# A change to a kernel

A Trainium2 kernel in Tile. Each change is traced through the code before it is run; then its result is given, and at the end why.

## The inputs

From the reference program:

~~~python
D_MODEL = 1024
BATCH = 1
SEQ = 2048
DEPTH = 1
DEC_BATCH = 8
DEC_SEQ = 8
PAST_LEN = 16384
PAGE_SIZE = 128
D_MIX = 2 * D_MODEL
W_POOL = D_MIX // 2
W_LRU = D_MIX - W_POOL
POOL_WINDOWS = (2, 4, 8, 16)
N_POOL_GROUPS = 4
POOL_GROUP = W_POOL // N_POOL_GROUPS
POOL_BUF = 15
LRU_HEADS = 8
LRU_HEAD_DIM = W_LRU // LRU_HEADS
CONV_WIDTH = 4
CONV_BUF = CONV_WIDTH - 1
LRU_C = 8.0
NORM_EPS = 1e-6
D_IN = 2 * W_POOL + 2 * W_LRU
kernel_name = "hymba_pool_rglru_decoder_step"
_drawn_inputs = setup_inputs
def setup_inputs(seed: int = 0) -> dict:
    key = jax.random.key(seed)
    ks = jax.random.split(key, 20)
    f32 = jnp.float32
    a0 = jax.random.uniform(ks[15], (DEPTH, W_LRU), f32, 0.9, 0.999)
    a_base = a0 ** (1.0 / LRU_C)
    return {
        "x_prompt": jax.random.normal(ks[0], (BATCH, SEQ, D_MODEL), f32),
        "x_sample": jax.random.normal(ks[1], (DEC_BATCH, DEC_SEQ, D_MODEL), f32),
        "state_pool": jax.random.normal(ks[2], (DEPTH, DEC_BATCH, POOL_BUF, W_POOL), f32),
        "state_conv": jax.random.normal(ks[3], (DEPTH, DEC_BATCH, CONV_BUF, W_LRU), f32),
        "state_lru": 0.5 * jax.random.normal(ks[4], (DEPTH, DEC_BATCH, W_LRU), f32),
        "norm_pre": 1.0 + 0.1 * jax.random.normal(ks[5], (DEPTH, D_MODEL), f32),
        "norm_post": 1.0 + 0.1 * jax.random.normal(ks[6], (DEPTH, D_MODEL), f32),
        "w_in": jax.random.normal(ks[7], (DEPTH, D_MODEL, D_IN), f32) * D_MODEL ** -0.5,
        "pool_w": jax.random.normal(ks[8], (DEPTH, N_POOL_GROUPS, POOL_GROUP, POOL_GROUP), f32) * POOL_GROUP ** -0.5,
        "pool_scale": 1.0 + 0.1 * jax.random.normal(ks[9], (DEPTH, W_POOL), f32),
        "conv_w": jax.random.normal(ks[10], (DEPTH, CONV_WIDTH, W_LRU), f32) * CONV_WIDTH ** -0.5,
        "conv_b": 0.02 * jax.random.normal(ks[11], (DEPTH, W_LRU), f32),
        "lru_wa": jax.random.normal(ks[12], (DEPTH, LRU_HEADS, LRU_HEAD_DIM, LRU_HEAD_DIM), f32) * LRU_HEAD_DIM ** -0.5,
        "lru_ba": 0.02 * jax.random.normal(ks[13], (DEPTH, W_LRU), f32),
        "lru_wx": jax.random.normal(ks[14], (DEPTH, LRU_HEADS, LRU_HEAD_DIM, LRU_HEAD_DIM), f32) * LRU_HEAD_DIM ** -0.5,
        "lru_bx": 0.02 * jax.random.normal(ks[16], (DEPTH, W_LRU), f32),
        "lru_lam": jnp.log(a_base) - jnp.log1p(-a_base),
        "w_out": jax.random.normal(ks[17], (DEPTH, D_MIX, D_MODEL), f32) * D_MIX ** -0.5,
    }
def setup_inputs(seed=0):
    import zlib
    import numpy as np
    out = dict(_drawn_inputs(seed))
    spreads = {}
    factors = {'lru_ba': 8.0, 'lru_bx': 7.673}
    for name, (base, spread) in spreads.items():
        noise = np.random.default_rng([zlib.crc32(name.encode()), seed]).standard_normal(out[name].shape)
        drawn = base * np.exp(spread * noise) if base else spread * noise
        out[name] = __import__('jax').numpy.asarray(drawn.astype(out[name].dtype))
    for name, factor in factors.items():
        out[name] = (out[name] * factor).astype(out[name].dtype)
    return out
~~~

## The kernel

This version passes the check below. Parts that the changes do not touch are left out, as marked.

~~~python
import math
from contextlib import ExitStack
import numpy as np
import concourse.bass as bass
import concourse.tile as tile
from concourse import mybir
from concourse._compat import with_exitstack
F32 = mybir.dt.float32
F32R = mybir.dt.float32r
I32 = mybir.dt.int32
AF = mybir.ActivationFunctionType
ALU = mybir.AluOpType
P = 128
D = 1024
KT = D // P
T_P = 2048
N_S, S_S = 8, 8
T_ALL = T_P + N_S * S_S
CW = 426
CHUNKS = [(s, min(s + CW, T_ALL)) for s in range(0, T_ALL, CW)]
NCH = len(CHUNKS)
LAST = NCH - 1
XO = 16
XR = [(s - (XO if e == T_ALL else 0), e) for s, e in CHUNKS]
assert all(b - a <= CW for a, b in XR)
PW = T_P - CHUNKS[LAST][0]
PB = 15
CB = 3
SP_ST = PB + S_S
SC_ST = CB + S_S
W_LRU_LAST = PW + N_S * SC_ST
TW = max(PB + CW, W_LRU_LAST, 512)
EW = max(PB + CW, PB + PW + N_S * SP_ST, 512)
NG = 4
WINDOWS = (2, 4, 8, 16)
NH = 8
NBLK = 16
EPS = 1e-6
LOG2E = 1.4426950408889634
LN2_HI = 0.693359375
LN2_LO = -2.12194440e-4
ROUND = 12582912.0
PIECE = 512
C_SCALE, C_CW, C_CB, C_BA, C_BX, C_LAM, C_NP = 0, 8, 40, 48, 56, 64, 72
N_PAR = 80
WIN_LATE = (3,)
T3, T1, T2, T4 = range(4)
# ... lines 48 to 54 stand in the diff
N_FILL = 2
R_AT = 7
N_TT = (T_ALL + P - 1) // P
@with_exitstack
def hymba_kernel(
    ctx: ExitStack,
    tc: tile.TileContext,
# ... lines 62 to 67 stand in the diff
    w_out: bass.AP,
    par: bass.AP,
    norm_post: bass.AP,
    st_pool: bass.AP,
    st_conv: bass.AP,
    st_lru: bass.AP,
    y: bass.AP,
    o_pool: bass.AP,
    o_conv: bass.AP,
    o_lru: bass.AP,
):
    nc = tc.nc
    sb = ctx.enter_context(tc.tile_pool(name="sb", bufs=1))
    ps = ctx.enter_context(tc.tile_pool(name="ps", bufs=4, space=bass.MemoryType.PSUM))
    def t_tile(name, dtype=F32):
        return sb.tile([P, TW], dtype, tag="t", bufs=T_BUFS, name=name)
    def e_tile(name):
        return sb.tile([P, EW], F32, tag="e", bufs=E_BUFS, name=name)
    def raw_tile(name):
        return sb.tile([P, 512], F32, tag="raw", bufs=RAW_BUFS, name=name)
    def half_tile(name, dtype=F32R):
        return sb.tile([P, 2, 4 * P], dtype, tag="whl", bufs=8, name=name)
    def z_psum(name):
        return ps.tile([P, 512], F32, tag="z", bufs=4, name=name)
    def s_psum(name):
        return ps.tile([P, 512], F32, tag="s", bufs=4, name=name)
    def split(hi, lo, src, hi_eng, lo_eng):
        if hi_eng is nc.scalar:
            hi_eng.copy(out=hi, in_=src)
        else:
            hi_eng.tensor_copy(out=hi, in_=src)
        lo_eng.tensor_tensor(out=lo, in0=src, in1=hi.bitcast(F32), op=ALU.subtract)
    nc.scalar.preload_act_table_set("natural_log_exp_and_others")
    parT = sb.tile([P, N_PAR], F32, name="parT")
    def col(base, i):
        return parT[:, base + i:base + i + 1]
    ones = sb.tile([P, P], F32, name="ones")
    nc.vector.memset(ones, 1.0)
    epsT = sb.tile([P, 2], F32, name="epsT")
# ... lines 107 to 116 stand in the diff
    lam4 = sb.tile([P, NH], F32, name="lam4")
    def softplus4():
        lam = parT[:, C_LAM:C_LAM + NH]
        V = nc.vector
        s8 = sb.tile([P, 6, NH], F32, name="s8")
        n8 = sb.tile([P, NH], I32, name="n8")
        z, n, r, q, e, m = (s8[:, i, :] for i in range(6))
        V.tensor_scalar(out=m, in0=lam, scalar1=-1.0, scalar2=0.0, op0=ALU.mult, op1=ALU.max)
        V.scalar_tensor_tensor(out=z, in0=lam, scalar=-1.0, in1=lam, op0=ALU.mult, op1=ALU.max)
        V.tensor_scalar(out=n, in0=z, scalar1=LOG2E, scalar2=126.0, op0=ALU.mult, op1=ALU.min)
        V.tensor_scalar(out=n, in0=n, scalar1=ROUND, scalar2=-ROUND, op0=ALU.add, op1=ALU.add)
        V.scalar_tensor_tensor(out=r, in0=n, scalar=LN2_HI, in1=z, op0=ALU.mult, op1=ALU.subtract)
        V.scalar_tensor_tensor(out=r, in0=n, scalar=LN2_LO, in1=r, op0=ALU.mult, op1=ALU.add)
        V.tensor_scalar(out=r, in0=r, scalar1=-1.0, scalar2=None, op0=ALU.max)
        V.tensor_scalar(out=q, in0=r, scalar1=1.0 / math.factorial(8), scalar2=None, op0=ALU.mult)
        for i in range(7, 0, -1):
            V.scalar_tensor_tensor(out=q, in0=q, scalar=1.0 / math.factorial(i), in1=r, op0=ALU.add, op1=ALU.mult)
        V.tensor_scalar(out=n, in0=n, scalar1=-1.0, scalar2=127.0, op0=ALU.mult, op1=ALU.add)
        V.tensor_copy(out=n8, in_=n)
        V.tensor_scalar(out=n8, in0=n8, scalar1=23, scalar2=None, op0=ALU.logical_shift_left)
        V.scalar_tensor_tensor(out=e, in0=q, scalar=1.0, in1=n8.bitcast(F32), op0=ALU.add, op1=ALU.mult)
        V.tensor_scalar(out=q, in0=e, scalar1=2.0, scalar2=None, op0=ALU.add)
        V.reciprocal(out=q, in_=q)
        V.tensor_tensor(out=e, in0=e, in1=q, op=ALU.mult)
        V.tensor_tensor(out=r, in0=e, in1=e, op=ALU.mult)
        V.tensor_scalar(out=q, in0=r, scalar1=1.0 / 15, scalar2=None, op0=ALU.mult)
        for i in range(6, 0, -1):
            V.scalar_tensor_tensor(out=q, in0=q, scalar=1.0 / (2 * i + 1), in1=r, op0=ALU.add, op1=ALU.mult)
        V.scalar_tensor_tensor(out=q, in0=q, scalar=1.0, in1=e, op0=ALU.add, op1=ALU.mult)
        V.scalar_tensor_tensor(out=q, in0=q, scalar=2.0, in1=m, op0=ALU.mult, op1=ALU.add)
        V.tensor_scalar(out=lam4, in0=q, scalar1=4.0, scalar2=None, op0=ALU.mult)
    mixed = tc.dram_tile([P, NBLK, T_ALL], F32, name="mixed")
    def load_w(blk):
        t = []
        for h in range(2):
            r = raw_tile(f"wr{blk}_{h}")
            nc.sync.dma_start(out=r, in_=w_in[blk, :, 512 * h:512 * (h + 1)])
            t.append(half_tile(f"w{blk}_{h}"))
            split(t[h][:, 0, :], t[h][:, 1, :], r, nc.scalar, nc.gpsimd)
        return t
    def load_small(src, n, name):
        r = raw_tile(name + "r")
        nc.sync.dma_start(out=r[:, :n], in_=src)
        return split_small(r, n, name)
    def split_small(r, n, name):
        t = sb.tile([P, 2, 512], F32R, tag="sw", bufs=1, name=name)
        split(t[:, 0, :n], t[:, 1, :n], r[:, :n], nc.scalar, nc.gpsimd)
        return t
    wtd = tc.dram_tile([P, 4, KT, PIECE], F32, name="wtd")
    s2d = tc.dram_tile([P, N_PAIR, 2, PIECE], F32, name="s2d")
    def tp_tile(name):
        return sb.tile([P, 512], F32, tag="tp", bufs=4, name=name)
    def half_slot(name, dtype):
        return sb.tile([P, KT * CW], dtype, tag="xn", bufs=2 * NCH, name=name)
    xn = [None] * NCH
    xraw = [None] * NCH
    def load_x(c, k0, k1):
        lo, hi = XR[c]
        W = hi - lo
        if xraw[c] is None:
            xraw[c] = half_slot(f"xr{c}", F32)
        dst = xraw[c][:, k0 * W:k1 * W].rearrange("p (k t) -> p k t", t=W)
        return nc.sync.dma_start(out=dst, in_=xt[:, k0:k1, lo:hi])
    def x_part(c, k):
        lo, hi = XR[c]
        W = hi - lo
        if xraw[c] is not None:
            return xraw[c][:, k * W:(k + 1) * W]
        t = raw_tile(f"x{c}_{k}")[:, :W]
        nc.sync.dma_start(out=t, in_=xt[:, k, lo:hi])
# ... lines 187 to 192 stand in the diff
        t = tok_box[i] = slot[:hi - lo, pos * D:(pos + 1) * D]
        nc.sync.dma_start(out=t, in_=x[lo:hi, :])
    def tok_square(i):
        t = tok_box[i]
        nc.scalar.activation(out=t, in_=t, func=AF.Square, accum_out=tok[:t.shape[0], 0, i:i + 1])
    def tok_rsqrt(i0, i1):
        V = nc.vector
        ms, u, r = (tok[:, i, i0:i1] for i in range(3))
        V.tensor_scalar(out=ms, in0=ms, scalar1=1.0 / D, scalar2=EPS, op0=ALU.mult, op1=ALU.add)
        nc.scalar.activation(out=r, in_=ms, func=AF.Ln)
        nc.scalar.activation(out=r, in_=r, func=AF.Exp, scale=-0.5)
# ... lines 204 to 227 stand in the diff
        if xn[c] is None:
            xn[c] = half_slot(f"xh{c}", F32R), half_slot(f"xl{c}", F32R)
        los = []
        def lo():
            if los:
                p, src = los.pop(0)
                lo_part(c, p, src, lo_engs[p.start // W * len(lo_engs) // KT])
        for k in range(KT):
            src = x_part(c, k)
            last = nc.vector.scalar_tensor_tensor(
                out=src, in0=src, scalar=col(C_NP, k), in1=r, op0=ALU.mult, op1=ALU.mult)
            n = 1 if xraw[c] is None or (c == 1 and k < 2) else 2
            if n == 1 or k % 2:
                k0 = k + 1 - n
                if n == 2:
                    src = xraw[c][:, k0 * W:(k + 1) * W]
                p = slice(k0 * W, (k + 1) * W)
                nc.scalar.copy(out=xn[c][0][:, p], in_=src)
                lo()
                los.append((p, src))
# ... lines 248 to 254 stand in the diff
        eng.tensor_tensor(out=xn[c][1][:, p], in0=src, in1=xn[c][0][:, p].bitcast(F32), op=ALU.subtract)
    def w_k(w, k):
        if len(w) == 2:
            return (w[k // 4][:, i, (k % 4) * P:(k % 4 + 1) * P] for i in range(2))
        o = k % 2 * 256 + w[4] * P
        return (w[k // 2][:, i, o:o + P] for i in range(2))
    def z_k(out, w, c, k, ext=False):
        W = XR[c][1] - XR[c][0]
        o = 0 if ext or c < LAST else XO
        wh, wl = w_k(w, k)
        xh, xl = (xn[c][i][:, k * W + o:(k + 1) * W] for i in range(2))
        nc.tensor.matmul(out, lhsT=wh, rhs=xh, start=(k == 0), stop=False)
        nc.tensor.matmul(out, lhsT=wh, rhs=xl, start=False, stop=False)
        nc.tensor.matmul(out, lhsT=wl, rhs=xh, start=False, stop=(k == KT - 1))
    def z_matmul(w, c, name, ext=False):
        lo, hi = XR[c] if ext else CHUNKS[c]
        out = z_psum(name)[:, :hi - lo]
        for k in range(KT):
            z_k(out, w, c, k, ext)
        return out
    def mm3(out, terms):
        n = len(terms)
        for i, (wh, wl, ah, al) in enumerate(terms):
# ... lines 278 to 282 left out
    def hist_tile(name):
        return sb.tile([P, 16], F32, tag="hist", bufs=4, name=name)
    def pool_evac(blk, j, c, Z, hist, rs):
        E = e_tile(f"e{blk}_{c}")
        W = CHUNKS[c][1] - CHUNKS[c][0]
        if c == 0:
            nc.gpsimd.memset(E[:, 0:PB], 0.0)
        elif hist is not None:
            nc.gpsimd.tensor_copy(out=E[:, 0:PB], in_=hist[:, :PB])
        if rs is not None:
            nc.vector.tensor_tensor(out=E[:, PB:PB + W], in0=Z, in1=rs, op=ALU.mult)
        elif c < LAST:
            nc.scalar.copy(out=E[:, PB:PB + W], in_=Z)
        else:
            if hist is None:
                nc.scalar.copy(out=E[:, 0:PB + PW], in_=Z[:, XO - PB:XO + PW])
                Z = Z[:, XO:]
            else:
                nc.scalar.copy(out=E[:, PB:PB + PW], in_=Z[:, :PW])
            nc.scalar.copy(
                out=seq8(E, PB + PW, SP_ST, PB, S_S),
                in_=Z[:, PW:].rearrange("p (s t) -> p s t", t=S_S),
            )
            sp = sb.tile([P, N_S, PB], F32, tag="sp", bufs=2, name=f"sp{blk}")
# ... lines 307 to 313 left out
    def pool_window(blk, g, c, E):
# ... lines 315 to 318 left out
        while sh < w:
            dst = (t_tile if g == 0 and c < LAST else e_tile)(f"s{blk}_{c}_{sh}")
            last = 2 * sh == w
            first = PB if last else 2 * sh - 1
# ... lines 323 to 328 left out
        W = CHUNKS[c][1] - CHUNKS[c][0]
        if c < LAST:
            nc.vector.scalar_tensor_tensor(
                out=d[:, :W], in0=S[:, PB:PB + W], scalar=1.0 / w, in1=E[:, PB:PB + W],
                op0=ALU.mult, op1=ALU.subtract)
        else:
            nc.vector.scalar_tensor_tensor(
                out=d[:, :PW], in0=S[:, PB:PB + PW], scalar=1.0 / w, in1=E[:, PB:PB + PW],
                op0=ALU.mult, op1=ALU.subtract)
            nc.vector.scalar_tensor_tensor(
                out=d[:, PW:W].rearrange("p (s t) -> p s t", t=S_S),
                in0=seq8(S, PB + PW, SP_ST, PB, S_S), scalar=1.0 / w,
                in1=seq8(E, PB + PW, SP_ST, PB, S_S), op0=ALU.mult, op1=ALU.subtract)
            op = sb.tile([P, N_S + 1, PB], F32, tag="op", bufs=1, name=f"op{blk}")
# ... lines 343 to 345 left out
        if c == 0:
            f = t_tile(f"df{blk}")
            nc.vector.tensor_tensor(out=f[:, :w - 1], in0=S[:, PB:PB + w - 1], in1=rcnt[:, :w - 1], op=ALU.mult)
            nc.vector.tensor_tensor(out=d[:, :w - 1], in0=f[:, :w - 1], in1=E[:, PB:PB + w - 1], op=ALU.subtract)
# ... lines 350 to 356 left out
    def pool_mm(g, c, ds, sgs, pw):
        Ys = []
        for j in range(2):
            Y = s_psum(f"y{2 * g + j}_{c}")[:, :CHUNKS[c][1] - CHUNKS[c][0]]
            mm3(Y, [
                (pw[:, 0, 256 * k + P * j:256 * k + P * (j + 1)], pw[:, 1, 256 * k + P * j:256 * k + P * (j + 1)],
# ... lines 363 to 366 left out
        lo, hi = CHUNKS[c]
# ... lines 368 to 372 left out
    def load_pw(g):
        return load_small(pool_w[g], 512, f"pw{g}")
    def fold_load(g, q):
        r = raw_tile(f"wt{g}_{q}")
        nc.sync.dma_start(out=r, in_=w_pt[g, q])
        h = sb.tile([P, EW], F32R, tag="e", bufs=E_BUFS, name=f"wth{g}_{q}")[:, :512]
        l = sb.tile([P, 512], F32R, tag="raw", bufs=RAW_BUFS, name=f"wtl{g}_{q}")
        split(h, l, r, nc.scalar, nc.gpsimd)
        return h, l
    def fold_mm(g, q, hr, pw):
        F = s_psum(f"f{g}_{q}")
        for kk in range(2):
            o = [256 * i + P * kk for i in range(2)]
            mm3(F[:, 256 * kk:256 * (kk + 1)], [
                (hr[0][:, o[i]:o[i] + P], hr[1][:, o[i]:o[i] + P],
                 pw[:, 0, 256 * i:256 * (i + 1)], pw[:, 1, 256 * i:256 * (i + 1)]) for i in range(2)])
        t = wA[q]
        split(t[:, 0, :], t[:, 1, :], F, nc.scalar, nc.vector)
    def fold_q(g, q, pw):
        fold_mm(g, q, fold_load(g, q), pw)
    def w_combos():
        for k in range(KT):
            r = {}
            for i, j in ((0, 0), (1, 1), (0, 1), (1, 0)):
                r[i, j] = tp_tile(f"wo{k}_{i}{j}")
                nc.sync.dma_start(
                    out=r[i, j], in_=w_out[(8 * i + k) * P:(8 * i + k + 1) * P, PIECE * j:PIECE * (j + 1)])
            def sub(j, o, a, b):
                nc.vector.tensor_tensor(out=o, in0=a, in1=b, op=ALU.subtract)
# ... lines 402 to 410 left out
    def load_in(t, blk):
        for h in range(2):
            r = raw_tile(f"wr{blk}_{h}")
            nc.sync.dma_start(out=r, in_=w_in[blk, :, 512 * h:512 * (h + 1)])
            split(t[h][:, 0, :], t[h][:, 1, :], r, nc.scalar, nc.gpsimd)
    def pool_direct(g, c, ds, sgs):
        lo, hi = CHUNKS[c]
# ... lines 418 to 422 left out
    def pool_tail(g, c, ds, sgs, pw):
        pool_out(g, c, sgs, pool_mm(g, c, ds, sgs, pw))
    def conv_stage(b, c, U, hist):
        W = CHUNKS[c][1] - CHUNKS[c][0]
        E = e_tile(f"u{b}_{c}")
        n = W if c < LAST else W_LRU_LAST
        if c < LAST:
            nc.scalar.copy(out=E[:, CB:CB + W], in_=U)
        else:
            nc.scalar.copy(out=E[:, CB:CB + PW], in_=U[:, :PW])
            nc.scalar.copy(
# ... lines 434 to 443 left out
        nc.scalar.activation(
            out=xs, in_=U if c < LAST else E[:, CB:CB + n], func=AF.Identity,
            scale=col(C_CW + 8 * CB, b), bias=col(C_CB, b))
# ... lines 447 to 464 left out
    def gate_matmuls(b, c, xh, xl):
        lw = lws[:, :, 256 * (b % 2):256 * (b % 2) + 256]
        n = xh.shape[-1]
        R = s_psum(f"r{b}_{c}")[:, :n]
        I = s_psum(f"i{b}_{c}")[:, :n]
        mm3(R, [(lw[:, 0, 0:P], lw[:, 1, 0:P], xh, xl)])
        mm3(I, [(lw[:, 0, P:2 * P], lw[:, 1, P:2 * P], xh, xl)])
        return R, I
    def lru_gates(b, c, xs, R, I):
        n = xs.shape[-1]
        rv = half_tile(f"rv{b}_{c}", F32)
        r, v = rv[:, 0, :n], rv[:, 1, :n]
        gi = t_tile(f"tg{b}_{c}")[:, :n]
        nc.scalar.activation(out=r, in_=R, func=AF.Sigmoid, bias=col(C_BA, b))
        nc.scalar.activation(out=gi, in_=I, func=AF.Sigmoid, bias=col(C_BX, b))
        nc.scalar.activation(out=r, in_=r, func=AF.Tanh, scale=lam4[:, b:b + 1])
        nc.scalar.activation(out=v, in_=r, func=AF.Identity, bias=ones[:, 0:1])
        nc.gpsimd.tensor_tensor(out=gi, in0=gi, in1=xs, op=ALU.mult)
        return r, gi, v
    def lru_scan(b, c, r, gi, v, prev_h):
# ... lines 485 to 488 left out
        nc.scalar.activation(out=v, in_=v, func=AF.Identity, scale=2.0, bias=neg1)
# ... lines 490 to 494 left out
            out=h, data0=v, data1=gi, initial=0.0 if c == 0 else prev_h, op0=ALU.mult, op1=ALU.add)
        nh = None
        if c < LAST:
            nh = hist_tile(f"hh{b}_{c}")[:, 0:1]
            nc.gpsimd.tensor_copy(out=nh, in_=h[:, CW - 1:CW])
        return h, nh
    def lru_out(b, c, h, sg):
        lo, hi = CHUNKS[c]
        W = hi - lo
        if c < LAST:
            nc.gpsimd.tensor_tensor(out=sg, in0=sg, in1=h, op=ALU.mult)
        else:
            nc.gpsimd.tensor_copy(out=ol[:, b, 0:1], in_=h[:, PW - 1:PW])
            nc.gpsimd.tensor_copy(
                out=ol[:, b, 1:].rearrange("p (s t) -> p s t", t=1), in_=seq8(h, PW, SC_ST, SC_ST - 1, 1))
            nc.gpsimd.tensor_tensor(out=sg[:, :PW], in0=sg[:, :PW], in1=h[:, :PW], op=ALU.mult)
            s3 = sg[:, PW:W].rearrange("p (s t) -> p s t", t=S_S)
            nc.gpsimd.tensor_tensor(out=s3, in0=s3, in1=seq8(h, PW, SC_ST, CB, S_S), op=ALU.mult)
    def lru_store(s):
        b, c = STEPS[s]
# ... lines 515 to 534 stand in the diff
        p = slice(k * CW, (k + 1) * CW)
        V.scalar_tensor_tensor(out=xn[0][1][:, p], in0=x_part(0, k), scalar=col(C_NP, k),
                               in1=xn[0][0][:, p].bitcast(F32), op0=ALU.mult, op1=ALU.subtract)
    xn[0] = half_slot("xh0", F32R), half_slot("xl0", F32R)
    slots = [half_slot(f"tok{i}", F32) for i in range(3)]
    r0 = sb.tile([P, LATE], F32, tag="late", bufs=1, name="r0")[:, :CW]
# ... lines 541 to 625 stand in the diff
            R0 = r_rows(0)
            A.copy(out=r0, in_=R0)
            for j in range(2):
                E, prevE0[j] = pool_evac(j, j, 0, Z0[j], None, r0)
                Es.append(E)
            for j in range(2):
                V.tensor_tensor(out=sgs0[j], in0=Z0[2 + j], in1=r0, op=ALU.mult)
        pend = (0, 0, ds0, sgs0, pw0)
        todo_silu = [(sg, sg) for sg in sgs0]
        prev = prevE0
        LO_ENGS = {2: [V], 3: [V, G, V, G], 4: [V, G]}
        for c in range(1, NCH):
            n = c + 1 if c < LAST else None
            W = CHUNKS[c][1] - CHUNKS[c][0]
            Z = [(s_psum if c == 1 else z_psum)(f"v{j}_{c}")[:, :W] for j in range(2)]
            E, ds, sgs = [None, None], [], []
            def evac(j):
                E[j], prev[j] = pool_evac(j, j, c, Z[j], prev[j], None)
            def gate(j, at=None, then=None, ps_tile=z_psum):
                Zg = ps_tile(f"g{j}_{c}")[:, :W]
# ... lines 646 to 652 stand in the diff
                for sg, Zg in todo_silu:
                    A.activation(out=sg, in_=Zg, func=AF.Silu)
# ... lines 655 to 670 stand in the diff
                Zg.append(gate(1, R2_AT, lambda: r2.append(r_rows(2))))
# ... lines 672 to 678 stand in the diff
                silus()
# ... lines 680 to 700 stand in the diff
            pool_out(0, c - 1, pend[3], Ys)
            if c == LAST:
                Ys = pool_mm(0, c, ds, sgs, pw0)
                pw = load_pw(1)
                hr = [fold_load(1, 0)]
            if c > 1:
# ... lines 707 to 713 stand in the diff
                fold_mm(1, 0, hr[0], pw)
                pool_out(0, c, sgs, Ys)
            pend = (0, c, ds, sgs, pw0)
    for q in range(1, 4):
        fold_q(1, q, pw)
    for j in range(2):
        load_in(wB[2 * j:2 * j + 2], 10 + j)
    combos = w_combos()
    for g in range(1, NG):
        prevE = [None, None]
        for c in range(NCH):
            with tc.issue_after(stores[-1].ins):
                for _ in range(3):
                    next(combos, None)
            W = CHUNKS[c][1] - CHUNKS[c][0]
            ds, sgs = [], []
            def values():
                for j in range(2):
                    blk = 2 * g + j
                    Z = z_matmul(wA[2 * j:2 * j + 2] if c == LAST else wA + [j], c, f"v{blk}_{c}", c == LAST)
                    if c == LAST and g + 1 == NG:
# ... lines 735 to 742 stand in the diff
                        load_in(wB[2 * j:2 * j + 2], blk + 10)
                    sg = t_tile(f"sg{blk}_{c}")[:, :W]
                    nc.scalar.activation(out=sg, in_=Z, func=AF.Silu)
                    sgs.append(sg)
# ... lines 747 to 755 stand in the diff
                values()
                if c == LAST - 1:
                    for j in range(2):
                        load_in(wA[2 * j:2 * j + 2], 2 * g + j)
                gate_blocks()
            if c < LAST:
                pool_direct(g, c, ds, sgs)
            pend = (g, c, ds, sgs, pw)
    wu, wgl = wv
    late = sb.tile([P, LATE], F32, tag="late", bufs=1, name="late")
    stc = late[:, 0:192].rearrange("p (b s t) -> p b s t", b=NH, t=CB)
    stl = late[:, 192:256].rearrange("p (b s) -> p b s", b=NH)
    oc = late[:, 256:472].rearrange("p (b t) -> p b t", b=NH)
    ol = late[:, 472:544].rearrange("p (b t) -> p b t", b=NH)
    with tc.issue_after(stores[-1].ins):
        nc.sync.dma_start(out=stc, in_=st_conv)
        nc.sync.dma_start(out=stl, in_=st_lru)
    with tc.issue_after(last.ins):
        softplus4()
    TILES = [(s, min(s + P, T_ALL)) for s in range(0, T_ALL, P)]
    SHORT = len(TILES) - 1
    def w_job(blk, h, box):
        def load():
            r = raw_tile(f"wr{blk}_{h}")
            nc.sync.dma_start(out=r, in_=w_in[blk, :, 512 * h:512 * (h + 1)])
            return r
        def work(r, lo_eng):
            t = half_tile(f"w{blk}_{h}")
# ... lines 784 to 786 left out
    def gate_w_job(b):
        def load():
            r = raw_tile(f"lw{b}")[:, :256]
            nc.sync.dma_start(out=r, in_=lru_w[b])
# ... lines 791 to 797 left out
    for b in range(NH):
        js = [[], [], [], [], []]
        if b == 0:
            js[0].append(gate_w_job(0))
        if b + 1 < NH:
            js[0].append(gate_w_job(b + 1))
            js[1].append(w_job(17 + b, 0, w_box))
            js[2].append(w_job(17 + b, 1, w_box))
            js[4] += [w_job(25 + b, h, w_box) for h in range(2)]
        for c in range(NCH):
            jobs[b, c] = js[c]
    def run_jobs(js, engs):
        rs = [j[0]() for j in js]
        for i, (j, r) in enumerate(zip(js, rs)):
            j[1](r, engs[i % len(engs)])
    wslots, acc_t = {}, []
    def region(r, k, i):
        p = r * KT + k
        if p // PER_SLOT not in wslots:
            wslots[p // PER_SLOT] = half_slot(f"ws{p // PER_SLOT}", F32R)
# ... lines 818 to 821 left out
    def w_load(j, k):
        n_wld[0] += 1
        r = stage(f"w{j}_{k}", n_wld[0] % 2)
        if j in W_SRC:
            i, h = W_SRC[j]
            src = w_out[(8 * i + k) * P:(8 * i + k + 1) * P, PIECE * h:PIECE * (h + 1)]
# ... lines 828 to 836 left out
    def acc(i):
        while len(acc_t) <= i:
            j = len(acc_t)
            if j < 2 * ACC_SLOT:
                if j % ACC_SLOT == 0:
                    acc_slot[0] = half_slot(f"ac{j}", F32)
# ... lines 843 to 847 left out
    ACC_SLOT = KT * CW // PIECE
    acc_slot = [None]
    def stage(name, e):
        return (raw_tile, tp_tile)[e](name)
    def load_a(i, q, e):
        lo, hi = TILES[i]
# ... lines 854 to 857 left out
    def fg_tile(name, dtype=F32R):
        return sb.tile([P, 2, 512], dtype, tag="fg", bufs=1, name=name)
    def split_a(name, src, lo_eng=None, tile_fn=None):
        t = (tile_fn or half_tile)(name)
        split(t[:, 0, :], t[:, 1, :], src, nc.scalar, lo_eng or nc.vector)
        return t
    def tt(out, a, b, op=ALU.subtract, eng=None):
        (eng or nc.vector).tensor_tensor(out=out, in0=a, in1=b, op=op)
    def product(bank, a, r, start, stop, c0=0, c1=PIECE):
        for k in range(KT):
# ... lines 868 to 872 left out
            nc.tensor.matmul(out, lhsT=al, rhs=wh, start=False, stop=stop and k == KT - 1)
    def product_short(bank, a, r):
        for k in range(KT):
            ah = a[k // 4][:, (k % 4) * P:(k % 4 + 1) * P]
            for i in range(2):
                nc.tensor.matmul(bank, lhsT=ah, rhs=region(r, k, i), start=(k == 0 and i == 0),
                                 stop=(k == KT - 1 and i == 1))
    A = {}
# ... lines 881 to 888 left out
    def prep_11(g, tile_fn=None):
        A["p1", g] = [split_a(f"a11_{g}_{e}", raws["a", g][e], None, tile_fn if e == 0 else None) for e in range(2)]
    def load_s3(g):
        raws["b", g] = [[load_a(2 * g + i, 0, e) for i in range(2)] for e in range(2)]
    def prep_s3(g):
        A["p7", g] = []
        for e in range(2):
            r11, r21 = raws["b", g][e]
            tt(r21, r11, r21)
            A["p7", g].append(split_a(f"s3_{g}_{e}", r21))
    def p1_mm(g):
        bank["a", g] = new_bank(f"p1_{g}")
        product(bank["a", g], A["p1", g], 0, True, True)
    def p1_out(g):
        nc.scalar.copy(out=acc(g), in_=bank["a", g])
# ... lines 904 to 906 left out
    def p7(g):
        b = new_bank(f"p7_{g}")
        product(b, A["p7", g], 1, True, True)
        tt(acc(N_PAIR + g), b, acc(g), ALU.add)
    def short_a(q):
        lo, hi = TILES[SHORT]
# ... lines 913 to 927 left out
    def prep_s2(g):
        A["p6", g] = []
        for e in range(2):
# ... lines 931 to 933 left out
            A["p6", g].append(split_a(f"s2_{g}_{e}", x1))
            nc.sync.dma_start(out=s2d[:, g, e, :], in_=x1)
    def prep_22(g):
        A["p4", g] = [split_a(f"a22_{g}_{e}", rr["z", g][e]) for e in range(2)]
    def prep_s1(g):
        A["p5", g] = [split_a(f"s1_{g}_{e}", rr["y", g][e]) for e in range(2)]
    def p6(g):
        b = new_bank(f"p6_{g}")
        product(b, A["p6", g], 2, True, True)
        tt(acc(2 * N_PAIR + g % 2), b, acc(g), ALU.add)
        tt(acc(N_PAIR + g), b, acc(N_PAIR + g), ALU.add)
    def p4(g):
        b = bank["c", g] = new_bank(f"p4_{g}")
        product(b, A["p4", g], 1, True, True)
        tt(acc(2 * N_PAIR + 2 + g % 2), b, acc(N_PAIR + g), ALU.add)
    def stats(i, n=P):
        return sb.tile([P, 8], F32, tag="st", bufs=3, name=f"st{i}")[:n]
    def load_res(i):
        lo, hi = TILES[i]
# ... lines 953 to 960 left out
    def rsqrt_cols(st, n_sq):
        V = nc.vector
        ms, r, u = st[:, 5:6], st[:, 6:7], st[:, 7:8]
        V.tensor_scalar(out=ms, in0=st[:, 0:1], scalar1=1.0 / D, scalar2=EPS, op0=ALU.mult, op1=ALU.add)
# ... lines 965 to 967 left out
        V.tensor_scalar(out=u, in0=ms, scalar1=-0.5, scalar2=None, op0=ALU.mult)
        V.reciprocal(out=r, in_=r)
        V.tensor_scalar(out=u, in0=u, scalar1=r, scalar2=r, op0=ALU.mult, op1=ALU.mult)
        V.tensor_scalar(out=r, in0=u, scalar1=1.5, scalar2=r, op0=ALU.add, op1=ALU.mult)
        return r
    def finish(i, os, r, xs):
        lo, hi = TILES[i]
# ... lines 975 to 981 left out
    def p5(g):
        b = new_bank(f"p5_{g}")
        product(b, A["p5", g], 0, True, True)
# ... lines 985 to 1001 left out
    def prep_12(g):
        A["p2", g] = [split_a(f"a12_{g}_{e}", rr["w", g][e]) for e in range(2)]
    def prep_s4(g):
        A["p3", g] = []
        for e in range(2):
            s2 = rr["s", g][e]
            tt(s2, rr["w", g][e], s2)
            A["p3", g].append(split_a(f"s4_{g}_{e}", s2))
    R21, R22 = 2, 1
    def p2(g):
        b = bank["d", g] = new_bank(f"p2_{g}")
        product(b, A["p2", g], R21, True, True)
        tt(acc(g), b, acc(g), ALU.add)
    def p3(g):
        b = bank["e", g] = new_bank(f"p3_{g}")
        product(b, A["p3", g], R22, True, True)
# ... lines 1018 to 1025 left out
    def p3_last(g):
        V = nc.vector
        i = 2 * g
        lo, hi = TILES[i]
# ... lines 1030 to 1035 left out
        ys = [raw_tile(f"y{i}_{h}") for h in range(2)]
# ... lines 1037 to 1040 left out
        for h, a in enumerate(halves):
            product(bs[h], A["p3", g], R22, True, True, a.start, a.stop)
        for h, a in enumerate(halves):
# ... lines 1044 to 1054 left out
    def short_1():
# ... lines 1056 to 1058 left out
        nc.scalar.copy(out=S_["fg"][:, 0, :], in_=b)
# ... lines 1060 to 1070 left out
        lo, hi = TILES[SHORT]
# ... lines 1072 to 1084 left out
    held = []
# ... lines 1086 to 1106 left out
    def gate_sg(s):
        b, c = STEPS[s]
        W = CHUNKS[c][1] - CHUNKS[c][0]
        sg = t_tile(f"lsg{b}_{c}")[:, :W]
        nc.scalar.activation(out=sg, in_=S[s]["G"], func=AF.Sigmoid)
        S[s]["sg"] = sg
    def gate_sg_mul(s):
        nc.vector.tensor_tensor(out=S[s]["sg"], in0=S[s]["sg"], in1=S[s]["G"], op=ALU.mult)
# ... lines 1115 to 1117 left out
    def gates(s):
        b, c = STEPS[s]
        t = S[s]
        R, I = gate_matmuls(b, c, *t["x"])
        t["rgv"] = lru_gates(b, c, t["xs"], R, I)
    lws = None
    V, G = nc.vector, nc.gpsimd
# ... lines 1125 to 1127 left out
    with tc.manual_schedule():
        for s, (b, c) in enumerate(STEPS):
            t = S[s] = {}
            last_b = b == NH - 1
            js = jobs[b, c]
            jr = [j[0]() for j in js]
# ... lines 1134 to 1136 left out
            if s == 0:
                pool_tail(*pend)
                lws = sb.tile([P, 2, 512], F32R, tag="sw", bufs=1, name="lws")
# ... lines 1140 to 1157 left out
            t["G"] = z_matmul(w_box[24 + b], c, f"lg{b}_{c}")
            for j, r in zip(js, jr):
# ... lines 1160 to 1206 left out
    gp = sb.tile([P, D], F32, tag="sw", bufs=1, name="gp")
# ... lines 1208 to 1235 left out
    for i, (n, g) in enumerate(order):
# ... lines 1237 to 1259 left out
            S_["a2"] = short_a(1)
        elif (n, g) == ("p6", N_PAIR - 1):
            load_region(2, "b21", 0, 8)
        elif (n, g) == ("p4", N_PAIR - 1):
            load_region(1, "b22", 0, 8)
        elif (n, g) == ("p3", 0):
            short_3(0)
            short_3(1)
            short_out()
T_BUFS = 9
RAW_BUFS = 4
E_BUFS = 4
_OUTS = [
    ((T_ALL, D), "float32"),
    ((8, P, N_S + 1, PB), "float32"),
    ((P, NH, (N_S + 1) * CB), "float32"),
    ((P, NH, N_S + 1), "float32"),
]
def _lay_out(inp):
    f = {k: np.asarray(v) for k, v in inp.items()}
# ... lines 1280 to 1285 stand in the diff
    def cols(v):
        return v.reshape(-1, P).T
    par = np.concatenate(
        [cols(f["pool_scale"][0]), cols(f["conv_w"][0].reshape(-1)), cols(f["conv_b"][0]), cols(f["lru_ba"][0]),
         cols(f["lru_bx"][0]), cols(f["lru_lam"][0]), cols(f["norm_pre"][0])], axis=1)
    norm_post = np.broadcast_to(f["norm_post"][0], (P, D))
# ... lines 1292 to 1298 stand in the diff
    from concourse.bass_utils import run_bass_kernel_spmd as _run
    nc = _bacc.Bacc("TRN2", target_bir_lowering=False, num_devices=1,
                      dynamic_dma_scratch_size=1024)
    arrays, args = {}, []
    for name, a in _lay_out(inputs).items():
        a = np.ascontiguousarray(a)
        arrays[f"in_{name}"] = a
        args.append(nc.dram_tensor(f"in_{name}", a.shape, mybir.dt.from_np(a.dtype), kind="ExternalInput").ap())
    for i, (shape, dtype) in enumerate(_OUTS):
        args.append(nc.dram_tensor(f"out_{i}", shape, mybir.dt.from_np(np.dtype(dtype)), kind="ExternalOutput").ap())
    with tile.TileContext(nc, schedule_with_timeline_sim=True) as tc:
        hymba_kernel(tc, *args)
    r = _run(nc, [arrays], core_ids=[0]).results[0]
    y, op, oc, ol = (r[f"out_{i}"] for i in range(len(_OUTS)))
    y_p = y[:T_P].reshape(1, T_P, D)
    y_s = y[T_P:].reshape(N_S, S_S, D)
    op = op.transpose(2, 3, 0, 1).reshape(N_S + 1, PB, D)
    oc = oc.reshape(P, NH, N_S + 1, CB).transpose(2, 3, 1, 0).reshape(N_S + 1, CB, D)
    ol = ol.transpose(2, 1, 0).reshape(N_S + 1, D)
    c = np.ascontiguousarray
    return (c(y_p), c(y_s), c(op[None, :1]), c(oc[None, :1]), c(ol[None, :1]),
            c(op[None, 1:]), c(oc[None, 1:]), c(ol[None, 1:]))
~~~

## The check

Each version is built for the chip and then run in the instruction-level simulator with its race detector on. The run must end, and the outputs must be finite and agree with the reference within bounds. A version can fail by a data race, a semaphore race, a deadlock, NaN or inf, wrong values, a read of memory that it has not written, or a refusal by the build. The simulator fills memory that was never written with NaN and refuses most reads of bytes that still belong to an earlier tile. Tile gives a tile its slot at its first write; tiles of one tag take their slots in the order in which the code first writes them, while other ready work may be reordered; a deadlock over slots is found when the kernel is built.

## Change 1, to the kernel above

~~~diff
--- before.py
+++ after.py
@@ -48,7 +48,7 @@
 PER_SLOT = KT * CW // (2 * PIECE)
 N_PAIR = T_P // (2 * P)
 LATE = 544
-R1_AT = 5
+R1_AT = 13
 R0_AT = 2
 R2_AT = 4
 N_WARM = 8
@@ -62,6 +62,7 @@
     xt: bass.AP,
     x: bass.AP,
     w_in: bass.AP,
+    w_pair: bass.AP,
     w_pt: bass.AP,
     pool_w: bass.AP,
     lru_w: bass.AP,
@@ -107,10 +108,12 @@
     nc.vector.memset(epsT[:, 0:1], EPS)
     nc.vector.memset(epsT[:, 1:2], -1.0)
     epsT, neg1 = epsT[:, 0:1], epsT[:, 1:2]
-    ident = sb.tile([P, P], F32, name="ident")
-    nc.gpsimd.memset(ident, 1.0)
-    nc.gpsimd.affine_select(out=ident, in_=ident, pattern=[[-1, P]], compare_op=ALU.is_equal, fill=0.0,
+    ident = sb.tile([P, P], F32R, name="ident")
+    eye = sb.tile([P, P], F32, tag="sw", bufs=1, name="eye")
+    nc.gpsimd.memset(eye, 1.0)
+    nc.gpsimd.affine_select(out=eye, in_=eye, pattern=[[-1, P]], compare_op=ALU.is_equal, fill=0.0,
                             base=0, channel_multiplier=1)
+    nc.vector.tensor_copy(out=ident, in_=eye)
     rcnt = sb.tile([P, PB], F32, name="rcnt")
     for i in range(PB):
         nc.gpsimd.memset(rcnt[:, i:i + 1], 1.0 / (i + 1))
@@ -187,6 +190,7 @@
         return t
     tok = sb.tile([P, 3, N_TT], F32, name="tok")
     nc.vector.memset(tok, 1.0)
+    rs = sb.tile([P, 2, N_TT], F32R, name="rs")
     tok_box = {}
     def load_tok(i, slot, pos):
         lo, hi = i * P, min((i + 1) * P, T_ALL)
@@ -204,24 +208,20 @@
         V.tensor_tensor(out=u, in0=ms, in1=r, op=ALU.mult)
         V.scalar_tensor_tensor(out=u, in0=u, scalar=-0.5, in1=r, op0=ALU.mult, op1=ALU.mult)
         V.scalar_tensor_tensor(out=r, in0=u, scalar=1.5, in1=r, op0=ALU.add, op1=ALU.mult)
-    diags = {}
+        V.tensor_copy(out=rs[:, 0, i0:i1], in_=r)
+        V.tensor_tensor(out=rs[:, 1, i0:i1], in0=r, in1=rs[:, 0, i0:i1].bitcast(F32), op=ALU.subtract)
     def r_parts(c):
         lo, hi = XR[c]
         for i in range(lo // P, (hi - 1) // P + 1):
             n = min(P, T_ALL - i * P)
             yield i, n, max(lo, i * P), min(hi, i * P + n)
-    def r_diag(c):
-        lo = XR[c][0]
-        dg = diags[c] = tp_tile(f"dg{c}")
-        for i, n, a, b in r_parts(c):
-            nc.scalar.activation(out=dg[:n, a - lo:b - lo], in_=ident[:n, a - i * P:b - i * P], func=AF.Copy,
-                                 scale=tok[:n, 2, i:i + 1])
     def r_rows(c):
         lo, hi = XR[c]
         R = s_psum(f"r{c}")[:, :hi - lo]
         for i, n, a, b in r_parts(c):
-            nc.tensor.matmul(R[:, a - lo:b - lo], lhsT=ones[:n, :], rhs=diags[c][:n, a - lo:b - lo],
-                             start=True, stop=True)
+            for h in range(2):
+                nc.tensor.matmul(R[:, a - lo:b - lo], lhsT=rs[:n, h, i:i + 1].to_broadcast([n, P]),
+                                 rhs=ident[:n, a - i * P:b - i * P], start=h == 0, stop=h == 1)
         return R
     def normalise(c, r, lo_engs, squares={}, reload={}):
         W = XR[c][1] - XR[c][0]
@@ -248,7 +248,8 @@
                 for j in squares.get(k, ()):
                     tok_square(j)
                     if j in reload:
-                        load_tok(reload[j], slots[2], j % 3)
+                        i, slot, pos = reload[j]
+                        load_tok(i, slots[slot], pos)
         lo()
         return last
     def lo_part(c, p, src, eng):
@@ -515,20 +516,15 @@
         lo, hi = CHUNKS[c]
         nc.sync.dma_start(out=mixed[:, 8 + b, lo:hi], in_=S[s]["sg"])
     V, G, A = nc.vector, nc.gpsimd, nc.scalar
-    WST = {0: 0, 1: 1, 8: 2}
-    wst = half_slot("wst", F32)
-    w9r = [raw_tile(f"w9r{h}") for h in range(2)]
-    wt = {b: [half_tile(f"w{b}_{h}") for h in range(2)] for b in (0, 1, 8, 9)}
-    wA, wB = wt[0] + wt[1], wt[8] + wt[9]
-    def stage_w(b, h0, h1):
-        o = 1024 * WST[b]
-        nc.sync.dma_start(out=wst[:, o + 512 * h0:o + 512 * h1], in_=w_in[b, :, 512 * h0:512 * h1])
-    def w_src(b, h):
-        return wst[:, 1024 * WST[b] + 512 * h:1024 * WST[b] + 512 * (h + 1)] if b in WST else w9r[h]
-    def w_hi(b, h, eng):
-        (eng.copy if eng is A else eng.tensor_copy)(out=wt[b][h][:, 0, :], in_=w_src(b, h))
-    def w_lo(b, h, eng):
-        eng.tensor_tensor(out=wt[b][h][:, 1, :], in0=w_src(b, h), in1=wt[b][h][:, 0, :].bitcast(F32), op=ALU.subtract)
+    wA, wB = ([half_tile(f"w{n}{q}") for q in range(4)] for n in "AB")
+    wraw = [[raw_tile(f"wr{i}{q}") if (i + q) % 2 == 0 else tp_tile(f"wr{i}{q}") for q in range(4)] for i in range(2)]
+    def load_wq(i, q, eng=nc.sync):
+        eng.dma_start(out=wraw[i][q], in_=w_pair[i, q])
+    def wq_hi(i, q, eng):
+        (eng.copy if eng is A else eng.tensor_copy)(out=(wA, wB)[i][q][:, 0, :], in_=wraw[i][q])
+    def wq_lo(i, q, eng):
+        w = (wA, wB)[i][q]
+        eng.tensor_tensor(out=w[:, 1, :], in0=wraw[i][q], in1=w[:, 0, :].bitcast(F32), op=ALU.subtract)
     def x_hi(k):
         A.activation(out=xn[0][0][:, k * CW:(k + 1) * CW], in_=x_part(0, k), func=AF.Copy, scale=col(C_NP, k))
     def x_lo(k):
@@ -541,85 +537,62 @@
     Z0 = [z_psum(n)[:, :CW] for n in ("v0_0", "v1_0", "g0_0", "g1_0")]
     prevE0, ds0 = [None, None], []
     with tc.manual_schedule():
+        nc.sync.dma_start(out=parT, in_=par)
         load_x(0, 0, 1)
-        stage_w(0, 0, 1)
-        nc.sync.dma_start(out=parT, in_=par)
+        load_wq(0, 0)
         load_x(0, 1, 2)
-        stage_w(1, 0, 1)
-        load_x(0, 2, 4)
-        stage_w(0, 1, 2)
-        load_x(0, 4, 6)
-        stage_w(1, 1, 2)
-        load_x(0, 6, 8)
-        stage_w(8, 0, 2)
-        for i in range(3, 7):
-            load_tok(i, slots[i // 6 * 2], i % 3)
-        for h in range(2):
-            nc.sync.dma_start(out=w9r[h], in_=w_in[9, :, 512 * h:512 * (h + 1)])
+        load_wq(1, 0)
+        for q in range(1, 4):
+            for k in range(2 * q, 2 * q + 2):
+                load_x(0, k, k + 1)
+            for i in range(2):
+                load_wq(i, q)
+        for n, i in enumerate((3, 4, 5, 6)):
+            load_tok(i, slots[n // 3], n % 3)
         for k in range(0, KT, 2):
             load_x(1, k, k + 2)
-        for i in range(3):
-            load_tok(i, slots[1], i)
-        for i in range(7, 9):
-            load_tok(i, slots[2], i % 3)
-        pw0r = raw_tile("pw0r")
-        nc.sync.dma_start(out=pw0r, in_=pool_w[0])
-        load_x(2, 0, 8)
+        for n, i in enumerate((0, 1, 2, 7, 8)):
+            load_tok(i, slots[(n + 4) // 3], (n + 4) % 3)
         warm = s_psum("warm")[:, :P]
         def ones_mm(n):
             for _ in range(n):
                 nc.tensor.matmul(warm, lhsT=ones, rhs=ones, start=True, stop=True)
         ones_mm(N_WARM)
         x_hi(0)
-        w_hi(0, 0, V)
+        wq_hi(0, 0, V)
         x_lo(0)
-        w_lo(0, 0, V)
+        wq_lo(0, 0, V)
         x_hi(1)
         x_lo(1)
-        w_hi(1, 0, V)
-        w_lo(1, 0, G)
-        for k in range(2, 4):
-            x_hi(k)
-            x_lo(k)
-        w_hi(0, 1, V)
-        w_lo(0, 1, V)
-        for k in range(4, 6):
-            x_hi(k)
-            x_lo(k)
-        w_hi(1, 1, V)
-        w_lo(1, 1, G)
-        for k in range(6, 8):
-            x_hi(k)
-            x_lo(k)
-        for h in range(2):
-            w_hi(8, h, A)
-            w_lo(8, h, G)
-        for i in range(3, 7):
+        wq_hi(1, 0, A)
+        wq_lo(1, 0, V)
+        for q in range(1, 4):
+            for k in range(2 * q, 2 * q + 2):
+                x_hi(k)
+                x_lo(k)
+            for i in range(2):
+                wq_hi(i, q, (V, A)[i])
+                wq_lo(i, q, V)
+        for i in (3, 4, 5, 6):
             tok_square(i)
-        for h in range(2):
-            w_hi(9, h, A)
-            w_lo(9, h, G)
-        load_tok(9, slots[2], 0)
-        load_x(3, 0, KT)
-        lag = 2
-        for k in range(KT + lag):
-            if k < KT:
-                z_k(Z0[0], wt[0], 0, k)
-            if k < lag + 1:
-                ones_mm(N_FILL)
-            if k >= lag:
-                z_k(Z0[1], wt[1], 0, k - lag)
+        load_tok(9, slots[1], 0)
+        pw0r = raw_tile("pw0r")
+        nc.sync.dma_start(out=pw0r, in_=pool_w[0])
+        load_x(2, 0, 8)
         tok_rsqrt(3, 7)
-        for k in range(KT):
-            z_k(Z0[2], wt[8], 0, k)
-        r_diag(1)
-        for k in range(KT):
-            if k == R1_AT:
-                r1 = r_rows(1)
-            z_k(Z0[3], wt[9], 0, k)
-        normalise(1, r1, [V], {1: (0,), 3: (1,), 5: (2,), 7: (7,)})
+        n = 0
+        for q in range(4):
+            for i in range(2):
+                for k in range(2 * q, 2 * q + 2):
+                    if n == R1_AT:
+                        r1 = r_rows(1)
+                    for j in range(2):
+                        z_k(Z0[2 * i + j], (wA, wB)[i] + [j], 0, k)
+                    if n < 2:
+                        ones_mm(N_FILL)
+                    n += 1
+        normalise(1, r1, [V], {1: (0,), 3: (1,), 5: (2,), 7: (7,)}, {0: (10, 1, 1), 1: (11, 1, 2), 2: (12, 2, 0)})
         tok_rsqrt(0, 3)
-        r_diag(0)
         pw0 = split_small(pw0r, 512, "pw0")
         Es, sgs0 = [], [t_tile(f"sg{j}_0")[:, :CW] for j in range(2)]
         def first_evac():
@@ -646,7 +619,7 @@
                 for k in range(KT):
                     if k == at:
                         then()
-                    z_k(Zg, wt[8 + j], c, k)
+                    z_k(Zg, wB + [j], c, k)
                 sgs.append(t_tile(f"sg{j}_{c}")[:, :W])
                 return sgs[j], Zg
             def silus():
@@ -655,16 +628,18 @@
             if c == 1:
                 for k in range(KT):
                     for j in range(2):
-                        z_k(Z[j], wt[j], c, k)
+                        z_k(Z[j], wA + [j], c, k)
                 Zg = [gate(0, R0_AT, first_evac, s_psum)]
                 for j in range(2):
                     evac(j)
+                load_tok(13, slots[2], 1)
                 for i in range(8, 10):
                     tok_square(i)
+                load_tok(14, slots[2], 2)
+                load_x(3, 0, KT)
                 tok_rsqrt(7, 10)
-                r_diag(2)
-                for i in range(10, 13):
-                    load_tok(i, slots[2], i % 3)
+                for i in range(10, 12):
+                    tok_square(i)
                 for j in range(2):
                     ds0.append(pool_window(j, 0, 0, Es[j]))
                 r2 = []
@@ -672,7 +647,7 @@
                 r = r2[0]
             else:
                 for k in range(KT):
-                    z_k(Z[0], wt[0], c, k)
+                    z_k(Z[0], wA + [0], c, k)
                     if k == R_AT and n:
                         r = r_rows(n)
                 evac(0)
@@ -680,21 +655,16 @@
                 if n and c not in WIN_LATE:
                     ds.append(pool_window(0, 0, c, E[0]))
                 for k in range(KT):
-                    z_k(Z[1], wt[1], c, k)
+                    z_k(Z[1], wA + [1], c, k)
                 evac(1)
             Ys = pool_mm(*pend)
             if c > 1:
                 Zg = [gate(0)]
             if n:
-                last = normalise(n, r, LO_ENGS[n], {1: (10,), 3: (11,), 5: (12,)} if c == 1 else {},
-                                 {i: i + 3 for i in range(10, 13)})
+                last = normalise(n, r, LO_ENGS[n], {1: (12,), 3: (13,)} if c == 1 else {},
+                                 {12: (15, 2, 0), 13: (16, 2, 1)})
             if c == 1:
-                for i in range(13, 17):
-                    tok_square(i)
-                    if i == 13:
-                        load_tok(16, slots[2], 1)
-                tok_rsqrt(10, 17)
-                r_diag(3)
+                tok_rsqrt(10, 14)
                 silus()
             while len(ds) < 2:
                 ds.append(pool_window(len(ds), 0, c, E[len(ds)]))
@@ -707,7 +677,9 @@
                 Zg.append(gate(1))
             todo_silu = Zg
             if c == 2:
-                r_diag(4)
+                for i in range(14, 17):
+                    tok_square(i)
+                tok_rsqrt(14, 17)
                 normalise(0, r0, [G])
             if c == LAST:
                 silus()
@@ -735,8 +707,8 @@
                         wv.append(load_w(16 + 8 * j))
                     E, prevE[j] = pool_evac(blk, j, c, Z, prevE[j], None)
                     ds.append(pool_window(blk, g, c, E))
-            def gate_blocks():
-                for j in range(2):
+            def gate_blocks(js=(0, 1)):
+                for j in js:
                     blk = 2 * g + j
                     Z = z_matmul(wB[2 * j:2 * j + 2], c, f"g{blk}_{c}")
                     if c == LAST and g + 1 < NG:
@@ -747,9 +719,10 @@
             if c == 0 and g > 1:
                 pool_tail(*pend)
                 pw = load_pw(g)
-                gate_blocks()
-                for q in range(4):
-                    fold_q(g, q, pw)
+                for j in range(2):
+                    gate_blocks((j,))
+                    for q in range(2 * j, 2 * j + 2):
+                        fold_q(g, q, pw)
                 values()
             else:
                 wv = []
@@ -1280,6 +1253,8 @@
     x = np.concatenate([f["x_prompt"].reshape(T_P, D), f["x_sample"].reshape(N_S * S_S, D)], axis=0)
     xt = x.T.reshape(KT, P, T_ALL).transpose(1, 0, 2)
     w_in = f["w_in"][0].reshape(KT, P, 32, P).transpose(2, 1, 0, 3).reshape(32, P, KT * P)
+    w_pair = np.stack([w_in[[b, b + 1]].reshape(2, P, 4, 2, P).transpose(2, 1, 3, 0, 4).reshape(4, P, 512)
+                       for b in (0, 8)])
     w_pt = f["w_in"][0][:, :D].T.reshape(NG, 2, P, 4, 256).transpose(0, 3, 2, 1, 4).reshape(NG, 4, P, 512)
     pool_w = f["pool_w"][0].reshape(NG, 2, P, 256).transpose(0, 2, 1, 3).reshape(NG, P, 512)
     lru_w = np.concatenate([f["lru_wa"][0], f["lru_wx"][0]], axis=-1)
@@ -1292,7 +1267,7 @@
     st_pool = f["state_pool"][0].transpose(2, 0, 1).reshape(8, P, N_S, PB)
     st_conv = f["state_conv"][0].transpose(2, 0, 1).reshape(NH, P, N_S, CB).transpose(1, 0, 2, 3)
     st_lru = f["state_lru"][0].transpose(1, 0).reshape(NH, P, N_S).transpose(1, 0, 2)
-    return dict(xt=xt, x=x, w_in=w_in, w_pt=w_pt, pool_w=pool_w, lru_w=lru_w, w_out=f["w_out"][0], par=par,
+    return dict(xt=xt, x=x, w_in=w_in, w_pair=w_pair, w_pt=w_pt, pool_w=pool_w, lru_w=lru_w, w_out=f["w_out"][0], par=par,
                 norm_post=norm_post, st_pool=st_pool, st_conv=st_conv, st_lru=st_lru)
 def kernel(**inputs):
     import concourse.bacc as _bacc
~~~

### Trace

1. Hunks in order.
- `R1_AT` 5 to 13: where `r_rows(1)` falls among the c=0 matmuls.
- New input `w_pair`, DRAM.
- `ident` becomes F32R; new `eye` in tag "sw".
- New `rs` [P,2,N_TT] F32R; `tok_rsqrt` writes it as a hi/lo pair.
- `r_diag` and the "tp" tiles `dg` go; `r_rows` multiplies a broadcast `rs` column by `ident`, two matmuls per part, PSUM tag "s".
- `reload` now carries (tile, slot, pos).
- `wst`, `w9r` and `wt` go; `wA`, `wB` are eight "whl" tiles; `wraw` takes four "raw" and four "tp" tiles.
- The prologue order of loads, splits and matmuls is rewritten; token tiles move among `slots`, tag "xn".
- c=1: `load_x(3, 0, KT)` moves here; squares of 12 and 13 go inside `normalise(2)`; squares of 14 to 16 move to the end of c=2.
- `gate_blocks` takes `js`; folds for g>1 interleave with gates.
- Host: `w_pair` laid out and returned.

2. Host layout against `w_k`. `w_in[[b, b+1]].reshape(2, P, 4, 2, P).transpose(2, 1, 3, 0, 4)` gives (q, p, kk, block, col), so the column is 256*kk + 128*block + col. `wA + [j]` has length 5, so `o = k % 2 * 256 + w[4] * P` in `w[k // 2]`. For k=5, j=1: tile 2, o=384, which is kk=1, block 1. The layout agrees. `_lay_out` returns `w_pair` right after `w_in`, and the signature lists it there, so positional arguments agree.

3. Tags for the weights. "whl" has bufs=8 and receives 4+4. `(i + q) % 2 == 0` selects (0,0), (0,2), (1,1), (1,3): four raw; the other four are tp, bufs=4. `pw0r` is the fifth raw and needs `wr00` released; its readers `wq_hi(0, 0, V)` and `wq_lo(0, 0, V)` come earlier in the code and depend only on instructions that are earlier still. That wait ends.

4. `eye` in "sw", bufs=1. It is written by memset and affine_select and read by `nc.vector.tensor_copy(out=ident, in_=eye)`; the next "sw" tile is `pw0`, split later. Nothing holds `eye` beyond the copy.

5. `r_rows` values. lhsT is r[i] repeated along M, [n,128]; rhs is identity columns, so the product is r of each token on every output partition. `start=h == 0` clears the bits of the whole bank, but earlier parts of R are finished sums on other columns, and clearing affects bits, not data, as the Trainium skill's PSUM page states. The second matmul accumulates on the columns just set. The hi/lo pair restores r closely. SBUF operands from PE are legal. The Trainium skill does not say whether a zero-step stationary operand is refused; nothing printed refuses it.

6. Which r exist when read? Chunk 1 (426..852) needs tiles 3 to 6: `tok_rsqrt(3, 7)` precedes. Chunk 0 needs 0 to 3. Chunk 2 needs 6 to 9: `tok_rsqrt(7, 10)`. Chunk 3 (1278..1704) needs 9 to 13: `tok_rsqrt(10, 14)` in c=1, read in c=2. Chunk 4 (1688..2112) needs 13 to 16: `tok_rsqrt(14, 17)` ends c=2, read in c=3. Each is written before use.

7. Token positions. 3,4,5 go to slots[0]; 6 to slot 1 pos 0; 0,1 to slot 1 pos 1,2; 2,7,8 to slot 2 pos 0,1,2. Then 9 replaces 6; 10, 11, 12 replace 0, 1, 2; 13 replaces 7; 14 replaces 8; 15 replaces 12; 16 replaces 13. Each replacement follows the square of the old occupant. So slots[0] ends after square 5, slots[1] after squares 9, 10, 11, and slots[2] only after squares 14, 15, 16.

8. Do the "xn" slots suffice? NCH=5, so `bufs=2 * NCH` is 10. First writes: xr0, tok0, tok1, xr1, tok2, xh0, xl0, xr2, then `normalise(1)` writes xh1, xl1: ten. xr3 is the eleventh, in c=1; tok0 is already finished, so it fits. `normalise(2)` writes xh2, xl2: xr1 ended with `normalise(1)`, and tok1 ended with `for i in range(10, 12): tok_square(i)` just before. It fits, with all ten in use: xr0, xh0, xl0, xh1, xl1, xr2, xr3, tok2, xh2, xl2.

9. c=2, `normalise(3, ...)` writes xh3 and xl3. xr2 ended with `normalise(2)`, freeing one slot. Is there a second?
- xr0 is still read by `normalise(0, r0, [G])` at the end of c=2.
- xh and xl of chunks 0, 1, 2 are read by later groups' `z_k`.
- xr3 is the source of this very normalise.
- tok2 holds 14, 15, 16, whose squares stand in `if c == 2:` after `normalise(n, ...)`.
The live tiles would be xr0, xr3, tok2, six xh/xl, plus xh3 and xl3: eleven for ten slots.
The earlier code squared 13 to 16 in c=1, so tok2 was gone and the count was exactly ten.

10. Can the missing slot arrive anyway? `with tc.manual_schedule():` encloses this stretch in code order. `LO_ENGS[3]` is `[V, G, V, G]`. Pair 0: V does k=0,1, ACT copies hi, taking the one free slot. Pair 1: V does k=2,3, ACT copies, then `lo()` puts pair 0's subtraction on V, the first write of xl3. It waits for tok2 or xr0.
V is FIFO, so k=4,5 wait behind it; ACT's copy of pair 2 waits for those; `tok_square(14)` to `tok_square(16)` stand behind that copy on ACT, also FIFO. tok2 is therefore never released. xr0's release is behind the same V instruction through `normalise(0)`. The cycle closes: xl3 waits for tok2's squares, which wait for V behind xl3.

11. Rest, briefly. Interleaved gates and folds: for c=0, g>1, `gate_blocks((0,))` reads `wB[0:2]` and the folds write `wA`; the sets are disjoint, and values() follows all four folds. `normalise(0)` rewrites xn[0] after the matmuls of c=0. Neither place adds a fault.

12. Weighing: the layouts, token order and r values hold up, and the residual doubt is whether the broadcast operand is accepted. The "xn" demand of eleven against ten at `normalise(3)` rests on printed lines and does not depend on timing. The forecast is a slot deadlock found at build, with xl3 waiting on tok2.

Verdict before the run: it deadlocks (chance of passing: 7 in 100).

### Result

The version deadlocked.

~~~text
DeadlockException: Deadlock detected!
Tile xl3_734 (needed by I-741, InstTensorTensor from kernel.py::256) is waiting for a slot of tag 'xn' of pool 'sb' (bufs=10); all of that tag's slots are held by tok2_118, xh0_114, xh1_325, xh2_560, xh3_733, xl0_115, xl1_326, xl2_561, xr0_127, xr3_477.
If the tiles on a line above must be live at the same time, raise bufs= for their tag or give some of them another tag.
  line 1284, in kernel: with tile.TileContext(nc, schedule_with_timeline_sim=True) as tc:
~~~

## Trying a fix

Steps 9 and 10 found this: the ten holders in the message include `tok2` and `xr0`, and `xl3` is the eleventh tile. A repair must put squares 14 to 16 ahead of `normalise(3)` on ACT, so that `tok2` ends first; raising `bufs` is not needed.

~~~diff
--- before.py
+++ after.py
@@ -661,4 +661,7 @@
             if c > 1:
                 Zg = [gate(0)]
+            if c == 2:
+                for i in range(14, 17):
+                    tok_square(i)
             if n:
                 last = normalise(n, r, LO_ENGS[n], {1: (12,), 3: (13,)} if c == 1 else {},
@@ -678,6 +681,4 @@
             todo_silu = Zg
             if c == 2:
-                for i in range(14, 17):
-                    tok_square(i)
                 tok_rsqrt(14, 17)
                 normalise(0, r0, [G])
~~~

The squares wait only for loads of 14, 15 and 16, whose old occupants were squared in c=1. `tok2` then ends before `xl3` is written, and the count is ten: `xr0`, `xr3` and eight xh/xl. At c=3 `xr0` and `xr3` are gone, so `xh4` and `xl4` fit. `tok_rsqrt(14, 17)` still precedes `r_rows(4)`. The risk is a fault the deadlock hid, in the broadcast matmuls or the interleaved folds; passing is likely. Chance of passing: 85 in 100.

The patched version passed the check.

The run confirms that moving the squares ahead of `normalise(3)` ends the deadlock and that no second fault shows in the simulator; the version was not run on a chip. The patch cures the fault: those squares now stand ahead of the copies of `normalise(3)` in ACT's queue. The "must" of the try is too strict, since the squares need only not stand behind the first write of `xl3`. An untested alternative is therefore the `squares` argument at k=1, which comes after the first copy into `xh3` and before that write. "wait only for loads" is too strong: on ACT they also stand behind `evac(1)`'s copy.

## Why change 1 failed

The deciding rule is in the section on the check: a tile takes its slot at its first write, so when no slot is free and every release that could free one stands behind that write, the slot never comes.

Before change 1, squares 13 to 16 ran in c=1. The last token tile was therefore gone before c=2, and the last tile that `normalise(3)` writes was the tenth live tile of its tag.

On a chip. The build stops while the instructions are being ordered, so no program exists and nothing reaches a chip.

The trace in hindsight. The forecast was right. Step 9 decided it with its count of live tiles, and step 10 supplied the cycle and named the subtraction that stuck, which the message confirms. Steps 7 and 8 hold as well.

Step 10 takes `tc.manual_schedule()` to keep code order, which no printed line states; the message fits that. The doubt in steps 5 and 12, whether the zero-step `to_broadcast` operand is accepted, is settled for the build and the simulator: the patched version keeps it and passes. The rest that step 11 judged sound showed no fault in that run either.

To carry over. When a change delays the last read of a staging tile, list the live tiles of its tag at each later first write, and, where they outnumber its slots, check that a last read which frees a slot does not stand behind that write.
